# A change to a kernel

A Trainium2 kernel in raw Bass. Each change is traced through the code before it is run; then its result is given, and at the end why.

## The inputs

From the reference program:

~~~python
D_MODEL = 1024
BATCH = 1
SEQ = 512
DEPTH = 1
MIX_WIDTH = D_MODEL
ATTN_WIDTH = D_MODEL // 2
GDN_WIDTH = MIX_WIDTH - ATTN_WIDTH
DIFF_HEAD_DIM = 128
DIFF_QK_DIM = DIFF_HEAD_DIM // 2
DIFF_HEADS = ATTN_WIDTH // DIFF_HEAD_DIM
ATTN_BLOCK = 128
GDN_HEAD_DIM = 128
GDN_HEADS = GDN_WIDTH // GDN_HEAD_DIM
CONV_WIDTH = 4
GDN_CHUNK = 64
IN_COLS = 3 * ATTN_WIDTH + 4 * GDN_WIDTH + 2 * GDN_HEADS
N_KEYS = 128
N_EXPERTS = N_KEYS * N_KEYS
PEER_HEADS = 8
PEER_TOPK = 16
PEER_KEY_DIM = 256
PEER_HALF = PEER_KEY_DIM // 2
PEER_BLOCK = 128
MOD_CHUNKS = 6
NORM_EPS = 1e-6
NEG_INF = -1e30
kernel_name = "hymba_diffattn_gdn_peer_layer"
_drawn_inputs = setup_inputs
def setup_inputs(seed: int = 0) -> dict:
    key = jax.random.key(seed)
    ks = jax.random.split(key, 24)
    D = D_MODEL
    def nrm(k, shape, scale):
        return jax.random.normal(k, shape, jnp.float32) * scale
    dt = jnp.exp(jax.random.uniform(ks[10], (DEPTH, GDN_HEADS), jnp.float32,
                                    minval=math.log(1e-3), maxval=math.log(1e-1)))
    return {
        "x": nrm(ks[0], (BATCH, SEQ, D), 1.0),
        "c": nrm(ks[1], (BATCH, D), 1.0),
        "w_mod": nrm(ks[2], (DEPTH, D, MOD_CHUNKS * D), 0.5 * D ** -0.5),
        "b_mod": nrm(ks[3], (DEPTH, MOD_CHUNKS * D), 0.01),
        "pre_mix_gain": 1.0 + nrm(ks[4], (DEPTH, D), 0.02),
        "post_mix_gain": 1.0 + nrm(ks[5], (DEPTH, D), 0.02),
        "pre_ffn_gain": 1.0 + nrm(ks[6], (DEPTH, D), 0.02),
        "post_ffn_gain": 1.0 + nrm(ks[7], (DEPTH, D), 0.02),
        "w_in": nrm(ks[8], (DEPTH, D, IN_COLS), D ** -0.5),
        "conv_w": nrm(ks[9], (DEPTH, CONV_WIDTH, 3 * GDN_WIDTH), CONV_WIDTH ** -0.5),
        "a_log": jnp.log(jax.random.uniform(ks[11], (DEPTH, GDN_HEADS), jnp.float32,
                                             minval=1.0, maxval=16.0)),
        "dt_bias": dt + jnp.log(-jnp.expm1(-dt)),
        "lambda_q1": nrm(ks[12], (DEPTH, DIFF_QK_DIM), 0.1),
        "lambda_k1": nrm(ks[13], (DEPTH, DIFF_QK_DIM), 0.1),
        "lambda_q2": nrm(ks[14], (DEPTH, DIFF_QK_DIM), 0.1),
        "lambda_k2": nrm(ks[15], (DEPTH, DIFF_QK_DIM), 0.1),
        "attn_norm_gain": 1.0 + nrm(ks[16], (DEPTH, DIFF_HEAD_DIM), 0.02),
        "gdn_norm_gain": 1.0 + nrm(ks[17], (DEPTH, GDN_HEAD_DIM), 0.02),
        "w_out": nrm(ks[18], (DEPTH, MIX_WIDTH, D), MIX_WIDTH ** -0.5),
        "w_query": nrm(ks[19], (DEPTH, D, PEER_HEADS * PEER_KEY_DIM), D ** -0.5),
        "sub_keys": nrm(ks[20], (DEPTH, PEER_HEADS, 2, N_KEYS, PEER_HALF), PEER_HALF ** -0.5),
        "expert_down": nrm(ks[21], (DEPTH, N_EXPERTS, D), D ** -0.5),
        "expert_up": nrm(ks[22], (DEPTH, N_EXPERTS, D), D ** -0.5),
    }
def setup_inputs(seed=0):
    import zlib
    import numpy as np
    out = dict(_drawn_inputs(seed))
    spreads = {}
    factors = {'post_ffn_gain': 8.0, 'lambda_q2': 4.591, 'gdn_norm_gain': 3.018}
    for name, (base, spread) in spreads.items():
        noise = np.random.default_rng([zlib.crc32(name.encode()), seed]).standard_normal(out[name].shape)
        drawn = base * np.exp(spread * noise) if base else spread * noise
        out[name] = __import__('jax').numpy.asarray(drawn.astype(out[name].dtype))
    for name, factor in factors.items():
        out[name] = (out[name] * factor).astype(out[name].dtype)
    return out
~~~

## The kernel

This version passes the check below. Parts that the changes do not touch are left out, as marked.

~~~python
import math
from contextlib import ExitStack
import concourse.bass as bass
from concourse import mybir
F32 = mybir.dt.float32
F32R = mybir.dt.float32r
BF16 = mybir.dt.bfloat16
I32 = mybir.dt.int32
U32 = mybir.dt.uint32
ALU = mybir.AluOpType
ACT = mybir.ActivationFunctionType
AX_X = mybir.AxisListType.X
P = 128
D = 1024
SEQ = 512
KD = D // P
NB = SEQ // P
H = 4
HD = 128
QK = 64
CH = 128
NCH = SEQ // CH
CJ = 64
EPS = 1e-6
NEG = -1e30
LOWEST = -3.4e38
LAMBDA_INIT = 0.8 - 0.6 * math.exp(0.0)
PH = 8
TOPK = 16
N_TILES = 128
T_VA, T_Z, T_KQ, T_GDN, T_OUT, T_QUERY = 0, 4, 8, 16, 28, 36
SLOT0 = T_KQ + 2
N_MOD = 48
T_DOWN = 52
T_UP = T_DOWN + N_TILES
T_ALL = T_UP + N_TILES
RAW = 4
SPLIT = 2
AHEAD = RAW + 2
WSLOT = 4
BEST = [9 + 24 * b for b in range(NB)]
NG = NB - 1
TD = NG * P
ROWS = 8
PICKS = PH * TOPK
APICK = 8
MGROUP = 32
DOWN_BANK = (6, 7, 4, 5)
GATE_TILE = 116
GATE_BANK = (4, 0)
ASQ_STEPS = (3, 5, 7, 8)
CELLS = N_TILES * P * TD
SGROUP = 8
# ... lines 54 to 59 stand in the diff
    return (3 * half + r % 2, r // 2) if r < 16 else (3 * half + 2, r - 16)
def build(nc, x, c, mod_tiles, mod_bias_col, gain_cols, in_tiles,
          ba_w, conv_col, a_log, dt_bias, lambdas, head_gain_cols, out_tiles, query_tiles, keys_t,
          expert_tiles, out):
    act_dram = nc.dram_tensor("act_scratch", (N_TILES, P, SEQ), F32).ap()
    gate_flat = nc.dram_tensor("gate_scratch", (CELLS + NG * P * PICKS,), F32).ap()
    gate_dram = gate_flat[0:CELLS].rearrange("(n p t) -> n p t", n=N_TILES, p=P)
    x1_dram = nc.dram_tensor("x1_scratch", (NB, P, D), F32).ap()
    with ExitStack() as ctx:
        def sem(name):
            return ctx.enter_context(nc.semaphore(name))
        cursor = [17408]
        def at(name, shape, dt, offset=None):
            size = 2 if dt == BF16 else 4
            for n in shape[1:]:
                size *= n
            offset = cursor[0] if offset is None else offset
            cursor[0] = offset + (size + 31) // 32 * 32
            assert cursor[0] <= 229344, (name, cursor[0])
            return nc.alloc_sbuf_tensor_at(name, shape, dt, offset=offset)
        ident = at("ident", [P, P], F32)
        acol = at("acol", [P, 2, KD], F32)
        bcol = at("bcol", [P, 2, KD], F32)
        gaincol = at("gaincol", [P, 4, KD], F32)
        modbcol = at("modbcol", [P, 6, KD], F32)
        small = at("small", [P, 64], F32)
        iota16 = at("iota16", [P, TOPK], BF16)
        iotaN = at("iotaN", [P, P], F32)
        gate_m_at = cursor[0]
        gate_m = at("gate_m", [P, D], F32)
        gate_f = at("gate_f", [P, D], F32)
        raw = at("raw", [P, RAW, D], F32)
        whi = at("whi", [P, SPLIT, D], F32R)
        wlo = at("wlo", [P, SPLIT, D], F32R)
        acts = cursor[0]
        act_hi = at("act_hi", [P, KD, SEQ], F32R)
        act_lo = at("act_lo", [P, KD, SEQ], F32R)
        phase = cursor[0]
        xn = at("xn", [P, NB, D], F32)
        kbeg = at("kbeg", [P, NB, 512], F32, phase)
        kdec = at("kdec", [P, NB, 512], F32)
        modx = at("modx", [P, 4, D], F32, phase)
        l2r = at("l2r", [P, 8, SEQ], F32, phase)
        modr = at("modr", [P, 8, D], F32)
        cursor[0] -= 4 * D * 4
        onat = at("onat", [P, NB, D], F32, cursor[0] - 4 * D * 4)
        xs2 = at("xs2", [P, NB, D], F32, cursor[0] - 4 * D * 4)
        kq = cursor[0]
        kaT = at("kaT", [P, H, SEQ], F32)
        qaT = at("qaT", [P, H, SEQ], F32)
        osq = at("osq", [P, NB * D], F32, kq)
        va_at = cursor[0]
        va = at("va", [P, NB, 512], F32)
        zs = at("zs", [P, NB, 512], F32)
        k_at = cursor[0] + 4 * SEQ * 4
        qkvT = at("qkvT", [P, 12, SEQ], F32)
        u = at("u", [P, NB, 512], F32, cursor[0] - 4 * SEQ * 4)
        t_base = cursor[0]
        Tm = at("Tm", [P, NB, 512], F32)
        TT = at("TT", [P, NB, 512], F32)
        PM = at("PM", [P, NB, 512], F32)
        after_t = cursor[0]
        bias = at("bias", [P, 2, 512], F32, t_base)
        pr = at("pr", [P, 2, 2, 512], F32)
        pT = at("pT", [P, 2, 512], F32)
        rel = at("rel", [P, 512], F32)
        negm = at("negm", [P, 512], F32)
        wk = at("wk", [P, 4, 512], F32, t_base + 2 * 512 * 4)
        vbeta = at("vbeta", [P, NB, 512], F32, after_t)
        c_row = at("c_row", [P, D], F32, after_t + D * 4)
        masks = at("masks", [P, 10, P], F32)
        state = at("state", [P, 512], F32)
        vnew = at("vnew", [P, 512], F32)
        ones = at("ones", [P, P], F32, cursor[0] - 512 * 4)
        mrow = at("mrow", [P, 576], F32, cursor[0] + 3 * P * 4)
        gsm = at("gsm", [P, 288], F32)
        baw = at("baw", [P, KD, 8], F32)
        modcol = at("modcol", [P, 6, KD], F32)
        gcol = at("gcol", [P, 2, KD], F32)
        baT = at("baT", [8, SEQ], F32, kq + 2 * H * SEQ * 4 - SEQ * 4)
# ... lines 140 to 193 left out
        bank = [ctx.enter_context(nc.psum_tensor(f"bank{i}", [P, 512], F32)) for i in range(8)]
        cursor[0] = phase
        S = at("S", [P, NB, 2 * PH, P], F32)
# ... lines 197 to 264 left out
        s_xT = sem("x_transposed")
# ... lines 266 to 340 left out
        s_x1 = [sem(f"x1_ready{b}") for b in range(NB)]
# ... lines 342 to 367 left out
        s_yqa = sem("y_first_half_squares")
# ... lines 369 to 384 left out
        def _(sp):
# ... lines 386 to 391 left out
            def load_mod(m):
                if m == 16:
                    sp.wait_ge(s_xT, KD)
                if 8 <= m < 40:
                    sp.wait_ge(s_modu, m - 7)
                dst, landed, _ = mod_slot(m)
# ... lines 398 to 430 left out
            for b in range(NB):
                sp.wait_ge(s_x1[b], 1)
# ... lines 433 to 495 left out
        def _(pool):
            g = nc.gpsimd
            g.memset(ident[:], 0.0)
# ... lines 499 to 511 left out
            g.affine_select(out=ident[:], in_=ident[:], compare_op=ALU.not_equal, fill=1.0, base=0,
# ... lines 513 to 590 left out
        def _(act):
# ... lines 592 to 615 left out
            def x_copied(k):
                act.wait_ge(s_xT, k + 1)
                sc.copy(qkvT[:, k, :], bank[k][:]).then_inc(s_xcp, 1)
            def h_made(k):
# ... lines 620 to 622 left out
                if k < 2:
                    act.wait_ge(s_xT, k + 1)
# ... lines 625 to 650 left out
            def shifted(half, buf):
                for k in range(KD + 1):
                    if k < KD and k % 2 == 0:
                        act.wait_ge(s_xT, KD * half + k + 1)
# ... lines 655 to 838 left out
            def x1_scale(b):
                act.wait_ge(s_rx, b + 1)
                sc.mul(xs2[:, b, :], xn[:, b, :], rx[:, b:b + 1]).then_inc(s_xs, 1)
# ... lines 842 to 844 left out
            for b in range(NB):
# ... lines 846 to 856 left out
                act.wait_ge(s_x1[b], 1)
# ... lines 858 to 933 left out
        def _(pe):
            mm = nc.tensor.matmul
            def split_wait(n):
                pe.wait_ge(s_lo, n + 1)
            def column_tile(slot, out_bank, h_low=None, whi=whi, wlo=wlo):
                for k in range(KD):
# ... lines 940 to 942 left out
                    mm(out_bank[:], whi[:, slot, w], act_hi[:, k, :], start=(k == 0), stop=False)
                    mm(out_bank[:], whi[:, slot, w], act_lo[:, k, :], start=False, stop=False)
                    last = mm(out_bank[:], wlo[:, slot, w], act_hi[:, k, :], start=False,
                              stop=(k == KD - 1))
                last.then_inc(s_used, 1)
            def natural_tile(slot, q, banks):
                for b in range(NB):
                    for kk in range(2):
# ... lines 951 to 953 left out
                        mm(banks[b][:], act_hi[:, k, a], whi[:, slot, w], start=(k == 0), stop=False)
                        mm(banks[b][:], act_hi[:, k, a], wlo[:, slot, w], start=False, stop=False)
                        last = mm(banks[b][:], act_lo[:, k, a], whi[:, slot, w], start=False,
# ... lines 957 to 960 left out
            for _ in range(WARM):
                mm(bank[0][:, 0:P], ident[:], ident[:], start=True, stop=True)
            pe.wait_ge(s_xs, 1)
            pe.wait_ge(s_xsd, 3)
            for k in range(KD):
                for b in range(NB):
                    last = nc.tensor.transpose(bank[k][:, b * P:(b + 1) * P],
                                               xn[:, b, k * P:(k + 1) * P], ident[:])
                last.then_inc(s_xT, 1)
# ... lines 970 to 977 left out
            for k in range(KD):
                mm(bank[2][0:8, :], baw_hi[:, k, :], act_hi[:, k, :], start=(k == 0), stop=False)
                mm(bank[2][0:8, :], baw_hi[:, k, :], act_lo[:, k, :], start=False, stop=False)
                last = mm(bank[2][0:8, :], baw_lo[:, k, :], act_hi[:, k, :], start=False,
# ... lines 982 to 987 left out
            for b in range(NB):
                last = nc.tensor.transpose(bank[3][:, b * 8:b * 8 + 8], baT[:, b * P:(b + 1) * P],
                                           ident[0:8, 0:8])
            last.then_inc(s_ba, 1)
            def scores(i):
# ... lines 993 to 1001 left out
                for m in range(2):
                    r = slice(m * QK, (m + 1) * QK)
                    last = mm(bank[2 + 2 * (i % 2) + m][:, 0:(b + 1) * P], qaT[r, h, b * P:(b + 1) * P],
                              kaT[r, h, 0:(b + 1) * P], start=True, stop=True)
                last.then_inc(s_sc, 1)
            def transposes(i):
# ... lines 1008 to 1010 left out
                for j in range(i % NB + 1):
                    last = nc.tensor.transpose(bank[6][:, j * P:(j + 1) * P],
                                               pr[:, i % 2, 0, j * P:(j + 1) * P], ident[:])
                last.then_inc(s_pt, 1)
            def values(i):
# ... lines 1016 to 1019 left out
                for j in range(b + 1):
                    last = mm(bank[7][:, 0:HD], pT[:, i % 2, j * P:(j + 1) * P],
                              va[:, j, h * HD:(h + 1) * HD], start=(j == 0), stop=(j == b))
                last.then_inc(s_av, 1)
            def norm_sums(n):
# ... lines 1025 to 1032 left out
                mm(bank[SUM_BANK[n]][:], ones[:], l2r[:, L2_ORDER[n], :], start=True,
# ... lines 1034 to 1051 left out
            def blk(t):
                return slice(t * P, (t + 1) * P)
# ... lines 1054 to 1058 left out
            mm(bank[7][:, 0:16], masks[:, M_U, :], g16(G_LOG), start=True, stop=True).then_inc(s_gc, 1)
            for t in range(NB):
# ... lines 1061 to 1066 left out
                for h in range(H):
                    last = mm(bank[ROW_BANK[t]][:, hs(h)], gB[:, 4 * t + h, :], masks[:, M_U, :],
# ... lines 1069 to 1074 left out
            for t in range(NB):
                for h in range(H):
                    last = mm(bank[4 + t][:, hs(h)], qkvT[:, 4 + h, blk(t)], qkvT[:, 4 + h, blk(t)],
# ... lines 1078 to 1080 left out
            for t in range(NB):
                pe.wait_ge(s_L, t + 1)
                for h in range(H):
                    last = nc.tensor.transpose(bank[t][:, hs(h)], LM[:, t, hs(h)], ident[:])
                last.then_inc(s_LT, 1)
                pe.wait_ge(s_t0, t + 1)
                for h in range(H):
                    last = nc.tensor.transpose(bank[4 + t][:, hs(h)], Tm[:, t, hs(h)], ident[:])
                last.then_inc(s_t1, 1)
            def qk_products(t):
# ... lines 1091 to 1094 left out
                for h in range(H):
                    last = mm(bank[6 + t % 2][:, hs(h)], qkvT[:, 4 + h, blk(t)], qkvT[:, h, blk(t)],
                              start=True, stop=True)
                last.then_inc(s_kg, 1)
            def vk_transposes(t):
# ... lines 1100 to 1102 left out
                for h in range(H):
                    nc.tensor.transpose(bank[6][:, hs(h)], qkvT[:, 8 + h, blk(t)], ident[:])
                for h in range(H):
                    last = nc.tensor.transpose(bank[7][:, hs(h)], qkvT[:, 4 + h, blk(t)], ident[:])
                last.then_inc(s_vt, 1)
            def level_p(n):
# ... lines 1109 to 1116 left out
                for h in range(H):
                    last = mm(bank[t % 2][:, hs(h)], LM[:, t, hs(h)], Tm[:, t, hs(h)], start=True, stop=True)
                last.then_inc(s_pp, 1)
            def level_t(n):
# ... lines 1121 to 1130 left out
                for h in range(H):
                    last = mm(bank[2 + t % 2][:, hs(h)], TT[:, t, hs(h)], PM[:, t, hs(h)],
                              start=True, stop=True)
                last.then_inc(s_tt, 1)
            def t_transposes(n):
# ... lines 1136 to 1139 left out
                for h in range(H):
                    last = nc.tensor.transpose(bank[4 + t % 2][:, hs(h)], Tm[:, t, hs(h)], ident[:])
                last.then_inc(s_tr, 1)
            def join_p(t):
# ... lines 1144 to 1146 left out
                for h in range(H):
                    last = mm(bank[t % 2][CJ:P, h * CJ:(h + 1) * CJ], LT[:, t, h * HD + CJ:(h + 1) * HD],
                              Tm[:, t, h * HD:h * HD + CJ], start=True, stop=True)
                last.then_inc(s_pp, 1)
            def join_t(t):
# ... lines 1152 to 1157 left out
                for h in range(H):
                    last = mm(bank[2 + t % 2][0:CJ, h * CJ:(h + 1) * CJ], PM[CJ:P, t, h * CJ:(h + 1) * CJ],
# ... lines 1160 to 1176 left out
            for t in range(NB):
# ... lines 1178 to 1183 left out
                for h in range(H):
                    mm(bank[2 * (t % 2)][:, hs(h)], TT[:, t, hs(h)], vbeta[:, t, hs(h)], start=True, stop=True)
                for h in range(H):
                    last = mm(bank[2 * (t % 2) + 1][:, hs(h)], kbeg[:, t, hs(h)], TT[:, t, hs(h)],
                              start=True, stop=True)
                last.then_inc(s_uw, 1)
            def gate_row(g):
                for k in range(KD):
                    last = mm(bank[GATE_BANK[g] + k // 4][:, blk(k % 4)],
                              gcol[:, g, k:k + 1].to_broadcast([P, P]), ident[:], start=True, stop=True)
                last.then_inc(s_gsp, 1)
            def head_transposes(k):
                if k == 0:
                    pe.wait_ge(s_ona, NB)
                if k == 4:
                    pe.wait_ge(s_on, NB)
                if k >= 2:
                    pe.wait_ge(s_olo, k - 1)
                for b in range(NB):
                    last = nc.tensor.transpose(bank[6 + k % 2][:, blk(b)], onat[:, b, blk(k)], ident[:])
                last.then_inc(s_oT, 1)
            head_transposes(0)
            head_transposes(1)
            pe.wait_ge(s_gcol, 1)
            pe.wait_ge(s_tc, 5 * NB)
            gate_row(0)
            pe.wait_ge(s_uwc, NB)
            for c in range(NCH):
                pe.wait_ge(s_st, c + 1)
                for h in range(H):
                    last = mm(bank[0][:, hs(h)], wT[:, c, hs(h)], state[:, hs(h)], start=True, stop=True)
                last.then_inc(s_wS, 1)
                if c == 0:
                    pe.wait_ge(s_qg, 1)
                if c >= 2:
                    pe.wait_ge(s_oc, c - 1)
                for h in range(H):
                    mm(bank[2 + c % 2][:, hs(h)], qkvT[:, h, blk(c)], state[:, hs(h)], start=(h == 0),
                       stop=False, skip_group_check=True)
                pe.wait_ge(s_vn, c + 1)
                if c < NCH - 1:
                    for h in range(H):
                        last = mm(bank[1][:, hs(h)], kdec[:, c, hs(h)], vnew[:, hs(h)], start=True, stop=True)
                    last.then_inc(s_kv, 1)
                for h in range(H):
                    last = mm(bank[2 + c % 2][:, hs(h)], QKT[:, c, hs(h)], vnew[:, hs(h)],
                              start=False, stop=True, skip_group_check=True)
                last.then_inc(s_qkv, 1)
                if c < 2:
                    head_transposes(2 + c)
            pe.wait_ge(s_gate, 1)
            def out_tile(n):
                split_wait(n)
                pe.wait_ge(s_olo, 2 * (n - T_OUT) + 2)
                h, l = out_weights(n)
                for b in range(NB):
                    if n == T_OUT and b == 2:
                        pe.wait_ge(s_oc, NCH)
                    for kk in range(2):
                        k = 2 * (n - T_OUT) + kk
                        mm(bank[b][:], o_hi(k)[:, blk(b)], h[:, kk, :], start=(k == 0), stop=False)
                        mm(bank[b][:], o_hi(k)[:, blk(b)], l[:, kk, :], start=False, stop=False)
                        last = mm(bank[b][:], o_lo(k)[:, blk(b)], h[:, kk, :], start=False, stop=(k == KD - 1))
                last.then_inc(s_used, 1)
            for n in range(T_OUT, T_OUT + 2):
                out_tile(n)
                for k in range(2 * (n - T_OUT) + 4, 2 * (n - T_OUT) + 6):
                    head_transposes(k)
            for n in range(T_OUT + 2, T_OUT + 4):
                out_tile(n)
            for b in range(NB):
                for q in range(4):
                    n = T_OUT + 4 + q
                    h, l = out_weights(n)
                    if b == 0:
                        split_wait(n)
                    for kk in range(2):
                        k = 2 * q + kk
                        o = bank[4 + b][:]
                        mm(o, o_hi(k)[:, blk(b)], h[:, kk, :], start=(k == 0), stop=False)
                        mm(o, o_hi(k)[:, blk(b)], l[:, kk, :], start=False, stop=False)
                        last = mm(o, o_lo(k)[:, blk(b)], h[:, kk, :], start=False, stop=(k == KD - 1))
                    if b == NB - 1:
# ... lines 1267 to 1273 stand in the diff
                    if k % 2:
# ... lines 1275 to 1283 stand in the diff
                    pe.wait_ge(s_key, 16)
                if n >= 2:
                    pe.wait_ge(s_S, n - 1)
                for b in range(NB):
                    last = mm(bank[4 + n % 2][:, blk(b)], qTs[:, n % 2, blk(b)], keys[:, n, :],
                              start=True, stop=True)
                last.then_inc(s_qs, 1)
            for n in range(17):
                if n < 16:
                    split_wait(T_QUERY + n)
                    if n >= 4:
                        pe.wait_ge(s_qT, n - 3)
                    column_tile(n % SPLIT, bank[n % 4], KD if n == 0 else None)
                if n >= 1:
                    key_scores(n - 1)
            def down_tile(i, j, free):
                t = i * 4 + j
                pe.wait_ge(s_lo, t + (T_DOWN + 1))
                if free:
                    pe.wait_ge(s_act, t - 3)
                column_tile(j, bank[DOWN_BANK[j]], None, whi4, wlo4)
            for j in range(4):
                if DOWN_BANK[j] == 4:
                    pe.wait_ge(s_S, 16)
                down_tile(0, j, False)
            with pe.Fori(1, GATE_TILE // 4 - 1) as i:
                for j in range(4):
                    down_tile(i, j, True)
            pe.wait_ge(s_gcol, 2)
            gate_row(1)
            with pe.Fori(GATE_TILE // 4 - 1, N_TILES // 4) as i:
                for j in range(4):
                    down_tile(i, j, True)
            pe.wait_ge(s_gate, 2)
            def up_half(j, b, half, start, stop):
                a = blk(b)
                w = slice(half * 512, (half + 1) * 512)
                o = bank[2 * b + half][:]
                mm(o, chi[:, j % WSLOT, a], whi4[:, j % WSLOT, w], start=start, stop=False,
                   skip_group_check=True)
                mm(o, chi[:, j % WSLOT, a], wlo4[:, j % WSLOT, w], start=False, stop=False,
                   skip_group_check=True)
                return mm(o, clo[:, j % WSLOT, a], whi4[:, j % WSLOT, w], start=False, stop=stop,
                          skip_group_check=True)
            def up_tile(t, j, start):
                pe.wait_ge(s_lo, t + (T_UP + 1))
                pe.wait_ge(s_clo, t + 1)
                for b in range(NG):
                    if start and b == 2:
                        pe.wait_ge(s_act, N_TILES)
                    for half in range(2):
                        last = up_half(j, b, half, start, False)
                last.then_inc(s_used, 1)
            for t in range(4):
                up_tile(t, t, t == 0)
            with pe.Fori(1, N_TILES // 4 - 1) as i:
                for j in range(4):
                    up_tile(i * 4 + j, j, False)
            for t in range(N_TILES - 4, N_TILES - LAST):
                up_tile(t, t % 4, False)
            for b in range(NG):
                for half in range(2):
                    for t in range(N_TILES - LAST, N_TILES):
                        if b == 0 and half == 0:
                            pe.wait_ge(s_lo, t + (T_UP + 1))
                            pe.wait_ge(s_clo, t + 1)
                        last = up_half(t, b, half, False, t == N_TILES - 1)
                    last.then_inc(s_yb, 1)
        @block.vector
        def _(dve):
            v = nc.vector
            tt, ts, stt = v.tensor_tensor, v.tensor_scalar, v.scalar_tensor_tensor
            def bc(ap16, t):
                return ap16[:, 4 * t:4 * t + 4].unsqueeze(2).to_broadcast([P, H, P])
            dve.wait_ge(s_pool, 1)
            lt = wk[:, 0, P:2 * P]
            xo = wk[:, 1, 0:P].bitcast(I32)
            xk = wk[:, 2:4, :].rearrange("p a n -> p (a n)").bitcast(I32)
            tt(lt, xij[:, 0, :], xij[:, 1, :], ALU.is_lt)
            tt(masks[:, M_STRICT, :], xij[:, 0, :], xij[:, 1, :], ALU.is_gt)
            tt(xo, xij[:, 0, :], xij[:, 1, :], ALU.bitwise_xor)
            v.drain()
            tt(masks[:, M_U, :], lt, ident[:], ALU.add)
# ... lines 1367 to 1556 left out
            def first_level(t):
# ... lines 1558 to 1568 left out
                tt(by_head(Tm[:, t, :]), ident[:].unsqueeze(1).to_broadcast([P, H, P]),
# ... lines 1570 to 1682 left out
            def y_by_gate(b, half):
                w = slice(half * 512, (half + 1) * 512)
                tt(xs2[:, b, w], bank[4 * half + b][:], gate_m[:, w], ALU.mult)
# ... lines 1686 to 1695 left out
            for b in range(NB):
# ... lines 1697 to 1703 left out
                stt(out=xn[:, b, :], in0=xs2[:, b, :], scalar=rstd[:, b:b + 1], in1=xn[:, b, :],
                    op0=ALU.mult, op1=ALU.add).then_inc(s_x1[b], 1)
# ... lines 1706 to 1708 left out
            ts(xs2[:, NB - 1, :], xn[:, NB - 1, :], rx[:, NB - 1:NB], None, ALU.mult).then_inc(s_xs1, 1)
            for k in range(0, KD, 2):
                dve.wait_ge(s_xT, KD + k + 2)
# ... lines 1712 to 1723 left out
            def splits(count):
                for _ in range(count):
# ... lines 1726 to 1730 left out
            def top16(lists, between):
                half = len(lists) // 2
                def maxima(part, w):
                    for vals, _, src in part:
# ... lines 1735 to 1738 left out
                def struck(part):
                    for vals, _, src in part:
# ... lines 1741 to 1968 left out
~~~

## The check

Each version is built for the chip and then run in the instruction-level simulator with its race detector on. The run must end, and the outputs must be finite and agree with the reference within bounds. A version can fail by a data race, a semaphore race, a deadlock, NaN or inf, wrong values, a read of memory that it has not written, or a refusal by the build. The simulator fills memory that was never written with NaN and refuses most reads of bytes that still belong to an earlier tile. The race detector takes semaphore waits and drains, with what follows from them, as order. Queue order serves between TensorE's matmuls and transposes, except in the row-tile case below; on another engine it does not order a compute instruction's write after an earlier compute instruction's read, whatever the distance. It also counts as data races, when nothing orders them, two engines on one PSUM bank and 32-partition quadrant, reads included; two matmuls from different row tiles of one tiling mode into one bank and quadrant; and two Pool instructions in which different Q7 cores both read or both write the same 16 partitions, the cores being counted from each operand's start partition. A wait on an engine's compute instruction covers its earlier compute instructions. Most reads of SBUF or PSUM bytes last written under another tensor's name are refused, padding included.

## Change 1, to the kernel above

~~~diff
--- before.py
+++ after.py
@@ -54,6 +54,7 @@
 LAST = 2
 EARLY = 32
 WARM = 10
+REWARM = 22
 FINISH = (3, 0, 1, 2)
 def mod_order(m):
     half, r = divmod(m, 24)
@@ -1267,7 +1268,15 @@
                         last.then_inc(s_used, 1)
                 if b < NB - 1:
                     last.then_inc(s_yb, 1)
+            def x1_transposes(k, blocks):
+                for b in blocks:
+                    last = nc.tensor.transpose(bank[4 + k % 4][:, blk(b)], xs2[:, b, blk(k)], ident[:])
+                return last
+            for _ in range(REWARM):
+                mm(bank[0][:, 0:P], ident[:], ident[:], start=True, stop=True)
             pe.wait_ge(s_xs, NB)
+            for k in range(3):
+                x1_transposes(k, range(NB - 1))
             pe.wait_ge(s_xs1, 1)
             for k in range(KD):
                 if k >= 4:
@@ -1275,9 +1284,7 @@
                         pe.wait_ge(s_hfo, k // 2 - 1)
                     else:
                         pe.wait_ge(s_hf, KD + k // 2 - 1)
-                for b in range(NB):
-                    last = nc.tensor.transpose(bank[4 + k % 4][:, blk(b)], xs2[:, b, blk(k)], ident[:])
-                last.then_inc(s_xT, 1)
+                x1_transposes(k, range(NB - 1, NB) if k < 3 else range(NB)).then_inc(s_xT, 1)
             def key_scores(n):
                 pe.wait_ge(s_qT, n + 1)
                 if n == 0:
~~~

### Trace

1. The hunks.
 - Hunk 1 adds `REWARM = 22`.
 - Hunk 2 defines `x1_transposes(k, blocks)`, which reads `xs2` and `ident` and writes `bank[4 + k % 4]`. It adds 22 matmuls into `bank[0][:, 0:P]` ahead of `pe.wait_ge(s_xs, NB)`. It also moves the transposes of blocks 0 to 2 for k = 0, 1, 2 ahead of `pe.wait_ge(s_xs1, 1)`.
 - Hunk 3 keeps block 3 for k < 3 and all four blocks for k >= 3, with one `s_xT` increment per k.

2. Are the early `xs2` reads covered? At the start, `pe.wait_ge(s_xs, 1)` stands beside `pe.wait_ge(s_xsd, 3)`, so one `s_xs` increment belongs to the first norm. `x1_scale(b)` does `sc.mul(xs2[:, b, :], ...).then_inc(s_xs, 1)`. Block 3 comes from the Vector `ts(xs2[:, NB - 1, :], ...)` on `s_xs1`. With three ScalarE blocks, `s_xs` reaches 1 + 3 = 4 = NB, which is the threshold waited for. Blocks 0, 1 and 2 are therefore written under the name `xs2` before PE reads them. Block 3 is read only after `s_xs1`.

3. Can the early transposes overrun live y sums? Half 1 puts block b in `bank[4 + b]`: banks 4, 5, 6 and 7 for b = 0 to 3. The early k = 0, 1, 2 write banks 4, 5 and 6. `y_by_gate(b, 1)` reads those banks into `xs2[:, b, w]`. The later `stt` forms `xn[:, b, :]` from that, raises `s_x1[b]`, and ScalarE scales the result afterwards. The `s_xs` wait of 4 follows from those for b = 0 to 2. Bank 7 is left alone until k = 3, after `s_xs1`, whose producer reads the finished block 3. The Vector use of banks 4 to 6 closes here; ScalarE's square reads are in left-out lines.

4. Semaphore count. In the k loop, k = 0 transposes only block 3 in bank 4 and then increments; blocks 0 to 2 went earlier on the same queue, and the Trainium skill's PSUM page says matmuls complete in program order. k = 2 does the same in bank 6; k = 3 transposes four blocks into bank 7; k = 7 ends at `s_xT` = 16. Readers such as `act.wait_ge(s_xT, KD * half + k + 1)` and `dve.wait_ge(s_xT, KD + k + 2)` get the same totals. A complete bank is still signalled by its last transpose. The k >= 4 reuse waits remain.

5. Operands of the added matmuls. `ident` is [128, 128] F32, as both operands, and the output is [128, 128] F32 in one bank. `ident` is written by Pool and was already read by the earlier `WARM` loop. The form is legal and no space is added. `start=True` clears the has_written bits of the whole of bank 0 and overwrites columns 0 to 127.

6. What does bank 0 hold at that point? `out_tile(n)` for n = 28 to 31 accumulates half 0 into `bank[b]`, so block 0's first 512 columns of y are in bank 0, finished at n = 31. Then b = 0 to 3 of half 1 run into banks 4 to 7. The next PE instructions are the 22 matmuls. The value in bank 0 is consumed by `tt(xs2[:, b, w], bank[4 * half + b][:], gate_m[:, w], ALU.mult)` with half = 0, b = 0, on VectorE. The semaphore named `y_first_half_squares` suggests another first-half reader, but its lines are not printed.

7. Is there a wait on PE between that read and the first added matmul? Between the last `out_tile` and the `REWARM` loop, the only wait is `split_wait(n)`, at b == 0, for n = 32, 33, 34, 35, meaning `s_lo` >= 33 to 36. No trip with b = 1, 2 or 3 waits at all. `last.then_inc(s_yb, 1)` is PE's own signal and orders nothing of VectorE before PE. Could `s_lo` = 36 carry the read? Only if the tile 35 split was ordered after the read of bank 0, on the splitting engine or through the waits before it. The reads need tile 31's products, while the splits feed the half 1 matmuls immediately after. The split order for the out tiles is in left-out lines, so this route is not fully excluded, but nothing printed supplies it.

8. Before the change, the next write to bank 0 was the query `column_tile(n % SPLIT, bank[n % 4], ...)` with n = 0, behind `s_xs`, `s_xs1` and the x1 transposes. `s_xs` = 4 implies x1 of block 0, hence the bank 0 read. The added matmuls stand ahead of that wait and lose its protection. Half 1's long matmul stream may leave VectorE time to finish, so values can survive, but elapsed time is not an order. The same bank and all four quadrants are touched by PE writes and a VectorE read.

9. Ranking: the early transposes close for `xs2` data and the Vector reads of banks 4 to 6. The unprotected bank 0 write is the leading fault and would be reported as a data race before any wrong number matters. The remaining doubt is the unseen producer order behind `s_lo`. The forecast is a PSUM race in bank 0.

Verdict before the run: it fails with a data race (chance of passing: 35 in 100).

### Result

The version failed with a data race.

~~~text
PsumBankConflict: PSUM bank conflict (core 0): PE WRITE(bank0) and the earlier Activation READ(bank0) both use PSUM bank 0, partitions 0-31, and nothing orders them: the earlier instruction is Activation instruction #292 and engine PE is only synchronized with Activation instructions through #291.
Prior Instruction I-3553 : ACT Activation out=[dt.float32@osq_74_set:[[4096, 128], [1, 512]], dt.float32@small_54_set+32:[[64, 128], [1, 1]]] in=[dt.float32@bank0_set:[[512, 128], [1, 512]], 0, 1, 0] func=ActivationFunctionType.Square  update:S[y_first_half_squares]++1
Current Instruction I-6102 :  PE Matmult out=[dt.float32@bank0_set:[[512, 128], [1, 128]]] in=[dt.float32@ident_49_set:[[128, 128], [1, 128]], dt.float32@ident_49_set:[[128, 128], [1, 128]]] start_tensor_calc=True stop_tensor_calc=True tile_size=(128, 128) tile_position=(0, 0) 
~~~

## Trying a fix

Steps 6 to 8 found it: I-6102 is the first `REWARM` matmul into `bank[0]`, and I-3553, Activation #292, is the suspected `y_first_half_squares` reader; PE is synchronized only through #291. A repair must order bank 0's ScalarE and VectorE reads first; `s_x1[0]` follows both.

~~~diff
--- before.py
+++ after.py
@@ -1273,4 +1273,5 @@
                     last = nc.tensor.transpose(bank[4 + k % 4][:, blk(b)], xs2[:, b, blk(k)], ident[:])
                 return last
+            pe.wait_ge(s_x1[0], 1)
             for _ in range(REWARM):
                 mm(bank[0][:, 0:P], ident[:], ident[:], start=True, stop=True)
~~~

The stt that raises `s_x1[0]` uses the gated product of bank 0 and `rstd` of block 0, which likely rests on the Square in the message, so both reads precede the added matmuls. No deadlock should arise, since the old `s_xs` wait already needed block 0. The remaining risk is left-out square reads of banks 4 to 6 behind the early transposes; `rstd` of blocks 0 to 2 should cover them. Chance of passing: 90 in 100.

The patched version passed the check.

The run confirms that the wait orders the added matmuls behind bank 0's readers; the patched version was not run on a chip. It cures the fault and gives up the overlap of those matmuls with the work on block 0 before `s_x1[0]`. The cause's "`s_x1[0]` follows both" rests for ScalarE on left-out lines, as the forecast's "likely" admits. The early transposes passed only together with this patch.

## Why change 1 failed

The deciding rule, in the task's check and the Trainium skill's PSUM page, is that two engines on one bank and quadrant need ordering. Before the change, `pe.wait_ge(s_xs, NB)` protected bank 0. The skill reports `PSUM_COLLISION`, status 1004 and wrong read data for an overlap; an earlier PE write would also destroy the sums in columns 0 to 127. Whether the accesses overlap in time on a chip was not tested.

The trace in hindsight. The forecast was right. Steps 7 and 8 decided it, and they hold. Steps 8 and 9 built the pair on the VectorE `tt` read; the message names ScalarE's `Square`, which step 6 only suspected from `y_first_half_squares`. Whether the VectorE read was also unordered is not shown. The doubt about `s_lo` in step 7 is settled for ScalarE: no wait before the `REWARM` loop carried that read to PE. Step 3 left ScalarE's half 1 reads open because those lines are left out; the patched version keeps the early transposes and raises no conflict.

To carry over. When warm-up matmuls are added ahead of an existing wait, list every other engine that still reads or writes the PSUM bank and quadrants they write, and find a wait before the first of them that covers each such access, directly or through what follows from it.
